# A change to a kernel

A Trainium2 kernel in raw Bass. Each change is traced through the code before it is run; then its result is given, and at the end why.

## The inputs

From the reference program:

~~~python
D_MODEL = 1024
BATCH = 1
SEQ = 256
DEPTH = 1
SSD_D_INNER = 1024
SSD_HEAD_DIM = 64
SSD_HEADS = SSD_D_INNER // SSD_HEAD_DIM
SSD_GROUPS = 2
SSD_STATE = 128
SSD_CONV = 4
SSD_CHUNK = 128
SSD_CONV_DIM = SSD_D_INNER + 2 * SSD_GROUPS * SSD_STATE
ATTN_HEAD_DIM = 128
ATTN_HEADS_PER_GROUP = 4
DILATED_GROUPS = ((128, 1), (512, 4), (2048, 16))
ATTN_HEADS = ATTN_HEADS_PER_GROUP * len(DILATED_GROUPS)
ATTN_WIDTH = ATTN_HEADS * ATTN_HEAD_DIM
ATTN_OUT_WIDTH = ATTN_HEADS_PER_GROUP * ATTN_HEAD_DIM
POOL_WINDOWS = (2, 4, 8, 16)
POOL_WIDTH = 1024
POOL_GROUP_WIDTH = POOL_WIDTH // len(POOL_WINDOWS)
N_BRANCHES = 3
D_FF = 4 * D_MODEL
EPS = 1e-6
IN_SIZES = (SSD_D_INNER, SSD_CONV_DIM, SSD_HEADS, ATTN_WIDTH, ATTN_WIDTH, ATTN_WIDTH, POOL_WIDTH, N_BRANCHES * D_MODEL)
IN_WIDTH = SSD_D_INNER + SSD_CONV_DIM + SSD_HEADS + 3 * ATTN_WIDTH + POOL_WIDTH + N_BRANCHES * D_MODEL
DEPTH_2 = 2
HEAD_DIM = 64
A_Q_HEADS = 8
A_KV_HEADS = 2
WINDOW = 128
N_BUCKETS = 32
def setup_inputs(seed=0):
    out = dict(first_inputs(seed))
    for name, value in second_inputs(seed + 1).items():
        if name != "x":
            out[name + "_2"] = value
    return out
def setup_inputs(seed=0):
    import zlib
    import numpy as np
    out = dict(_drawn_inputs(seed))
    spreads = {}
    factors = {'conv_b': 8.0,
     'd_skip': 6.009,
     'ssd_norm_w': 3.493,
     'q_norm_w': 7.292,
     'k_norm_w': 6.938,
     'pool_scale': 3.257,
     'rel_bias_2': 3.86,
     'norm_mix_w_2': 5.2,
     'norm_ffn_w_2': 6.277,
     'final_norm_w_2': 25.036,
     'attn_sinks_2': 48.611,
     'dn_norm_w_2': 8.0,
     'lru_conv_b_2': 39.894,
     'lru_gate_a_b_2': 200.0,
     'lru_gate_x_b_2': 64.0,
     'moe_router_b_2': 28.536}
    for name, (base, spread) in spreads.items():
        noise = np.random.default_rng([zlib.crc32(name.encode()), seed]).standard_normal(out[name].shape)
        drawn = base * np.exp(spread * noise) if base else spread * noise
        out[name] = jnp.asarray(drawn.astype(out[name].dtype))
    for name, factor in factors.items():
        out[name] = (out[name] * factor).astype(out[name].dtype)
    return out
~~~

## The kernel

This version passes the check below. Parts that the changes do not touch are left out, as marked.

~~~python
import math
from contextlib import ExitStack
import numpy as np
import concourse.bass as bass
from concourse import mybir
P = 128
F32 = mybir.dt.float32
F32R = mybir.dt.float32r
ACT = mybir.ActivationFunctionType
ALU = mybir.AluOpType
AX = mybir.AxisListType
D = 1024
S = 256
KT = D // P
# ... lines 15 to 35 left out
def constant_columns():
# ... lines 37 to 39 left out
    parts = {
        "ident": (k == m),
        "ones": np.ones((P, P)),
        "until": (k <= m),
        "after": (k > m),
# ... lines 45 to 86 left out
def row_plan():
# ... lines 88 to 101 left out
    return at, [sum(n for _, n in t) for t in tiles]
# ... lines 103 to 106 left out
LATER_STAGES = ("ff1", "ff2", "ffn", "ffn_down", "cd_xy", "cd_y", "cd_sc", "cd_out")
# ... lines 108 to 134 left out
def make_plan(w):
# ... lines 136 to 186 left out
    plan.add("cd_out", [([(0, rows_of(w["cd_w_out_2"][0], r, 4, 0, D))], 4, D, 2) for r in (0, 512, 1024)])
# ... lines 188 to 201 left out
    def __call__(self, ins, sem=None):
        sem = sem or self.step
# ... lines 204 to 206 left out
    def settle(self):
        self.eng.wait_ge(*self.last)
# ... lines 209 to 227 left out
LOUT, LRAW, LX, LY, LB, LR, LI, LA = 0, 3072, 5144, 7192, 9240, 12312, 14360, 16408
LH = LOUT
# ... lines 230 to 243 left out
def build(nc, w, consts_dram, const_at, out, scratch):
    with ExitStack() as ctx:
# ... lines 246 to 248 left out
        def sem(name):
            if name not in sems:
                sems[name] = ctx.enter_context(nc.semaphore(name))
            return sems[name]
        n_const = const_at["pool_first0"][0]
        n_early = const_at["slot_number"][0] + P
        consts = sb("consts", n_const)
# ... lines 256 to 262 left out
        small = sb("small", 640)
# ... lines 264 to 273 left out
        with ExitStack() as rounded:
            _, arena_split, ring_low, h_high = (
# ... lines 276 to 290 left out
        ps = ctx.enter_context(nc.psum_tensor("ps", [P, 8, 512], F32))
        A = alloc_views(arena_t)
        slab_a = A(SLAB_AT, 3, 2 * D)
        slab_b = slab[:].rearrange("p a n -> p (a n)").rearrange("p (a n) -> p a n", n=D)
        TABLES = {"pool": ("pool_first0", "dist00", POOL_AT), "dist": ("dist00", "bucket_line", DIST_AT)}
        def con(name):
            o, n = const_at[name]
            return consts[:, o:o + n]
        def table(name):
            first, _, at = TABLES[name[:4]]
# ... lines 301 to 313 left out
        ident, ones = con("ident"), con("ones")
# ... lines 315 to 330 left out
        def cd_tiles(x_, k0, k1):
            off = ((LR if k0 < KT else LOUT) + k0 * S) if x_ == 0 else (LX + k0 * S if k0 < KT else LRAW + 1032 + (k0 - KT) * S)
# ... lines 333 to 364 left out
        def _(sp):
            for t in range(TT):
                sp.dma_start(x[:, t, :], w["x"][0, t * P:(t + 1) * P, :]).then_inc(x_in, 16)
            sp.dma_start(consts[:, 0:n_early], consts_dram[:, 0:n_early]).then_inc(sem("consts_in"), 16)
# ... lines 369 to 378 left out
            for i, (pieces, kt, n, _) in enumerate(plan.chunks):
# ... lines 380 to 383 left out
                if i == RING:
                    sp.dma_start(consts[:, n_early:n_const], consts_dram[:, n_early:n_const]).then_inc(rows_in, 16)
# ... lines 386 to 432 left out
            sp.wait_ge(sem("vector2"), 6)
# ... lines 434 to 444 left out
        for i, (pieces, *_) in enumerate(plan.chunks):
# ... lines 446 to 452 left out
        def _(pool):
# ... lines 454 to 513 left out
            pool.wait_ge(sem("vector2"), 6)
# ... lines 515 to 528 left out
        def _(pe):
            def weights(name, c):
                i = plan.stage[name][0] + c
                pieces, kt, n, _ = plan.chunks[i]
# ... lines 533 to 548 left out
            def parts_of(name, c):
                i = plan.stage[name][0] + c
                n = plan.chunks[i][2]
                for q in plan.parts_of[i]:
                    _, k0, k1 = plan.parts[q]
                    _, high, low = split_views(q)
# ... lines 555 to 557 left out
            def feature_chunk(name, c, bank, first_of=None):
                for q, k0, k1, w_, last in parts_of(name, c):
                    tiles = w_[0].shape[2] // P
                    for x_, y_ in TERMS:
# ... lines 562 to 566 left out
                        for j in range(tiles):
                            for k in range(k0, k1):
                                end = last and (y_, k) == (1, k1 - 1) and (j % 2 == 1 or j == tiles - 1)
                                mm = pe.matmul(ps[:, bank + j // 2, (j % 2) * S:(j % 2 + 1) * S],
# ... lines 571 to 576 left out
            def token_part(name, c, i, outs, terms=TERMS):
                chunk = plan.stage[name][0] + c
                q = plan.parts_of[chunk][i]
                _, k0, k1 = plan.parts[q]
# ... lines 581 to 596 left out
            def token_chunk(name, c, bank):
                for i in range(4):
                    token_part(name, c, i, (ps[:, bank, :], ps[:, bank + 1, :]))
            def down_parts(name, n_chunks, lhs, ready, unit, by_token=None, between=None):
# ... lines 601 to 607 left out
                for c in range(n_chunks):
                    kept = []
                    size = plan.chunks[plan.stage[name][0] + c][1]
                    if by_token and c == 0:
                        for t in range(TT):
                            for k, (q, _, _, w_, last) in enumerate(parts_of(name, 0)):
# ... lines 614 to 625 left out
                    for q, k0, _, w_, last in parts_of(name, c):
                        pe.wait_ge(sem("low_part"), q + 1)
                        ready(n)
                        if c < n_chunks - 1 or k0 < size - 2:
# ... lines 630 to 632 left out
                            if last:
                                mm.then_inc(lin_done, 2 if name == "cd_out" else 1)
# ... lines 635 to 640 left out
                            kept.append((w_, n))
                        n += 1
                for t in range(TT):
                    for h in range(2):
                        for j, (w_, k) in enumerate(kept):
                            mm = terms(w_, k, t, h, False, j == 1)
                            if (t, h, j) == (1, 1, 0):
                                mm.then_inc(sem("part_done"), 1)
                                if between:
                                    between()
                        if t + h < 2:
                            mm.then_inc(sem("down_out"), 1)
                mm.then_inc(lin_done, 2 if name == "cd_out" else 1)
            def feature_pair(wt, j, bank, rhs=hT):
                tiles = min(2, wt.shape[2] // P - 2 * j)
                for i in range(tiles):
                    for k in range(KT):
                        mm = pe.matmul(ps[:, bank, i * S:(i + 1) * S], wt[:, k, (2 * j + i) * P:(2 * j + i + 1) * P],
                                       rhs[:, k, :], start=(k == 0), stop=(k == KT - 1))
                mm.then_inc(lin_done, 1)
            def turn_modulation(u):
                pe.wait_ge(sem("ada_ready"), u + 3)
                for j in range(2 * KT):
                    mm = pe.transpose(ps[:, j // 4, (j % 4) * P:(j % 4 + 1) * P], ada[:, j * P:(j + 1) * P], ident)
                mm.then_inc(sem("mod_summed"), 1)
            def modulation_columns(u):
                pe.wait_ge(sem("ada_ready"), u + 3)
                for j in range(2 * KT):
                    mm = pe.matmul(ps[:, 3, j:j + 1], ada[:, j * P:(j + 1) * P], ones[:, 0:1],
                                   start=True, stop=True)
                mm.then_inc(sem("mod_summed"), 1)
            def first_sums(h):
                pe.wait_ge(sem("ada_ready"), h + 1)
                for a in range(2):
                    for j in range(KT * a + 4 * h, KT * a + 4 * h + 4):
                        mm = pe.matmul(ps[:, 3 - h, j:j + 1], ada[:, j * P:(j + 1) * P], ones[:, 0:1], start=True, stop=True)
                mm.then_inc(sem("mod_summed"), 1)
            def modulation_gain(bank=2):
                for h in range(2):
                    mm = pe.matmul(ps[:, bank + h, :], ones, ada[:, 2 * D + h * 512:2 * D + (h + 1) * 512],
                                   start=True, stop=True)
                mm.then_inc(sem("mod_summed"), 1)
            def turn_token(u, t):
                src = A(XN_OF[u], TT, D)
                pe.wait_ge(sem("x_scaled"), TT * u + t + 1)
                for k in range(KT):
# ... lines 687 to 693 stand in the diff
                for t in range(TT):
                    turn_token(u, t)
            def bias_line(h):
                if h >= 2:
                    pe.wait_ge(sem("bias_line"), h - 1)
                pe.matmul(ps[:, 6 + h % 2, 0:383], A(LINE_LHS, 8, P)[0:33, h, :], A(BUCKET_AT, 383)[0:33, :],
                          start=True, stop=True).then_inc(sem("line_mm"), 1)
            pe.wait_ge(sem("operand_ready"), OPERAND_READY["line_lhs"])
            for h in range(4):
                bias_line(h)
            pe.wait_ge(rows_in, N_ROWS)
            for i, n in enumerate(row_n):
                mm = pe.transpose(ps[:, 2, i * P:i * P + n], A(ROWS_AT, 3, P)[0:n, i, :], ident[0:n, 0:n])
            mm.then_inc(sem("line_mm"), 1)
            turn_normed(0)
            first_sums(0)
            for h in range(4, 8):
                bias_line(h)
            pe.wait_ge(sem("cols_out"), len(row_n))
            first_sums(1)
            pe.wait_ge(sem("mod_taken"), 2)
            def qk_sums(c):
                pe.wait_ge(sem("qk_raw"), c + 1)
                if c:
                    pe.wait_ge(sem("qk_rstd"), c)
                for i in range(2):
                    mm = pe.matmul(ps[:, 4 + i, :], ones, A(QSQ[c % 2], 2, 512)[:, i, :], start=True, stop=True)
                mm.then_inc(sem("qk_ss"), 1)
            for c in range(6):
                if c >= 3:
                    pe.wait_ge(sem("qk_normed"), c - 2)
                feature_chunk("q" if c < 3 else "k", c % 3, QK_BANKS[c % 3], first_of=None if c else 0)
                if c:
                    qk_sums(c - 1)
            pe.wait_ge(sem("qk_normed"), 4)
            token_chunk("v", 0, 2)
            qk_sums(5)
            pe.wait_ge(sem("qk_normed"), 5)
            token_chunk("v", 1, 0)
            pe.wait_ge(sem("ada_ready"), 3)
            pe.wait_ge(sem("qk_normed"), 6)
            modulation_gain(6)
            pe.wait_ge(sem("vu_out"), 2)
            token_chunk("v", 2, 2)
            qT, kT, v = A(QT, HEADS, S), A(KTT, HEADS, S), A(VT, TT, HEADS * P)
            def attn_scores(i):
# ... lines 740 to 751 left out
            def attn_turn(i):
# ... lines 753 to 755 left out
                for b in range(3 * (i % 2 + 1)):
                    mm = pe.transpose(ps[:, 3 + b // 4, (b % 4) * P:(b % 4 + 1) * P],
                                      A(AP_, 2, 768)[:, i % 2, b * P:(b + 1) * P], ident)
# ... lines 759 to 802 left out
            for c in range(KT):
                g, bank, o = c // 2, 4 + c // 2, (c % 2) * S
                pe.matmul(ps[:, bank, o:o + P], u[:, 0, c * P:(c + 1) * P], table(f"pool_first{g}"), start=True, stop=True)
                pe.matmul(ps[:, bank, o + P:o + S], u[:, 0, c * P:(c + 1) * P], table(f"pool_prev{g}"),
                          start=True, stop=False)
                mm = pe.matmul(ps[:, bank, o + P:o + S], u[:, 1, c * P:(c + 1) * P], table(f"pool_same{g}"),
# ... lines 809 to 835 left out
            pe.matmul(ps[:, 5, 32:48], con("after"), dtA[:, 0, :], start=True, stop=True).then_inc(sem("product_done"), 1)
# ... lines 837 to 860 left out
            def turn_y(t):
                pe.wait_ge(sem("operand_ready"), OPERAND_READY[f"y_normed{t}"])
                for k in range(KT):
                    mm = pe.transpose(ps[:, 4 + 2 * t + k % 2, (k // 2) * P:(k // 2 + 1) * P],
                                      A(SRAW, TT, D)[:, t, k * P:(k + 1) * P], ident)
# ... lines 866 to 871 left out
            for t in range(TT):
                for c in range(KT):
                    mm = pe.transpose(ps[:, 4 + 2 * t + c // 4, (c % 4) * P:(c % 4 + 1) * P],
                                      xbcT[:, c, t * P:(t + 1) * P], ident)
# ... lines 876 to 878 left out
            for g in range(2):
                pe.transpose(ps[:, 0, g * P:(g + 1) * P], xbcT[:, 8 + g, 0:P], ident)
# ... lines 881 to 902 left out
            for b in range(8):
# ... lines 904 to 910 left out
                elif b < 7:
# ... lines 912 to 923 left out
            def turn_mix(t):
                pe.wait_ge(sem("gs_out"), 4)
                pe.wait_ge(sem("operand_ready"), OPERAND_READY[f"mix_done{t}"])
                for k in range(KT):
                    mm = pe.transpose(ps[:, 2 * t + k // 4, (k % 4) * P:(k % 4 + 1) * P],
                                      A(0, TT, D)[:, t, k * P:(k + 1) * P], ident)
# ... lines 930 to 950 left out
            for t in range(TT):
                for j in range(2):
# ... lines 953 to 961 left out
                    elif j == 0:
# ... lines 963 to 993 left out
            def window_turn(i):
# ... lines 995 to 1000 left out
                for b in range(4 * (t + 1)):
                    bank = 4 + par if t == 0 else 4 + b // 4
                    mm = pe.transpose(ps[:, bank, (b % 4) * P:(b % 4 + 1) * P], probs[:, par, b * P:(b + 1) * P], ident)
# ... lines 1004 to 1041 left out
            def decay_sums(b, bank):
                t, par = b // 2, b % 2
                pe.matmul(ps[:, bank, :], ident16, causal16.unsqueeze(1).broadcast_to([P, 4, P]), start=True, stop=False)
                for a in range(4):
                    c = t * 8 + 2 * a + par
                    mm = pe.matmul(ps[:, bank, a * P:(a + 1) * P], g16[:, c:c + 1].broadcast_to([P, P]), con("until64"),
                                   start=False, stop=(a == 3))
                mm.then_inc(sem("dn_seg"), 1)
            def pair_rows(cols_, rhs, bank):
                for a in range(4):
                    for t in range(TT):
                        o = (a % 2) * S + t * P
                        for par in range(2):
                            c = 8 * t + 2 * a + par
                            mm = pe.matmul(ps[64 * par:64 * par + 64, bank + a // 2, o:o + P],
# ... lines 1057 to 1064 left out
            def turn_kv(c0, bank):
                for t in range(TT):
                    for c in range(4):
                        mm = pe.transpose(ps[:, bank + t, c * P:(c + 1) * P], qkvT[:, c0 + c, t * P:(t + 1) * P], ident)
# ... lines 1069 to 1071 left out
            def pair_products(t):
                tok = slice(t * P, (t + 1) * P)
                for a in range(4):
                    for par in range(2):
                        lo, bank = 64 * par, 4 - 4 * par
                        mm = pe.matmul(ps[:, bank + a // 2, (a % 2) * S:(a % 2 + 1) * S], quads[lo:lo + 64, 1, a, tok],
# ... lines 1078 to 1082 left out
            def turn_inverse(l, b):
# ... lines 1084 to 1086 left out
                for a in range(4):
                    sl = slice(a * P, (a + 1) * P)
                    mm = pe.transpose(ps[:, U_BANK[b], sl], TTr[:, b, sl], ident)
                mm.then_inc(sem("dn_turn"), 1)
            pe.wait_ge(sem("l2_ln"), 1)
            pair_rows(beta16, ident, 4)
# ... lines 1093 to 1212 left out
            for t in range(TT):
# ... lines 1214 to 1217 left out
                for c in range(4):
                    mm = pe.transpose(ps[:, (2, 0)[t], c * P:(c + 1) * P], o_[:, t, c * P:(c + 1) * P], ident)
# ... lines 1220 to 1225 left out
                        mm = pe.matmul(ps[:, 4 + 2 * t + h, :], abT[:, 4 + k, t * P:(t + 1) * P],
                                       wt[:, k, h * 512:(h + 1) * 512], start=False, stop=(k == 3))
                    if t + h < 2:
                        mm.then_inc(sem("down_out"), 1)
            mm.then_inc(lin_done, 1)
            turn_normed(3)
            for c in range(6):
                for kind in range(2):
                    if c >= 1:
                        pe.wait_ge(sem("sw_silu") if kind == 0 else sem("sw_product"), 2 * c)
                    if (c, kind) == (0, 1):
                        pe.wait_ge(sem("gain_out"), 3)
                    feature_chunk("ffn", 2 * c + kind, 2 * kind if c + kind else 6, first_of=None if c + kind else 3)
            sw_hidden = halves(FH, 22)
            down_parts("ffn_down", 6, lambda x_, k: sw_hidden[x_][:, k, :], lambda k: pe.wait_ge(sem("pair_split"), PAIRS0["sw"] + k // 2 + 1), 4)
            turn_normed(4)
            xcc = A(LX, KT, S)
            def lru_product(at, g0):
                wt = A(at, KT, P)
                pe.wait_ge(sem("tables_in"), 64)
                for g in range(g0, g0 + 4):
                    if g >= 4:
                        pe.wait_ge(sem("lru_gate"), 2 * (g - 3))
                    else:
                        pe.wait_ge(sem("vector2"), 1 + g // 2)
                    for i in range(2):
                        n = 2 * (g % 4) + i
                        mm = pe.matmul(ps[:, 4 + g % 4, i * S:(i + 1) * S], wt[:, n, :], xcc[:, n, :],
                                       start=True, stop=True)
                    mm.then_inc(sem("product_done"), 1)
            for c in range(7):
                if c >= 2:
                    pe.wait_ge(sem("cd_out1"), 2 * c - 2)
                if c == 3:
                    lru_product(LRU_A, 0)
                if c == 4:
                    lru_product(LRU_X, 4)
                if c == 1:
                    pe.wait_ge(sem("gain_out"), 4)
                name, first = (("cd_xy", 0), ("cd_y", 3), ("cd_sc", 4))[(c >= 3) + (c >= 4)]
                feature_chunk(name, c - first, 2 * (c % 2) if c else 6, first_of=None if c else 4)
            pe.wait_ge(sem("lru_gate"), 16)
            down_parts("cd_out", 3, cd_tile, lambda k: pe.wait_ge(sem("pair_split"), PAIRS0["cd"] + k // 2 + 1), 5)
            pe.wait_ge(sem("mod_taken"), 7)
            modulation_gain()
            turn_token(5, 0)
# ... lines 1272 to 1282 stand in the diff
            pe.matmul(ps[:, 1, 8:16], ones, mask[:, 0, :], start=True, stop=False)
            pe.matmul(ps[:, 1, 8:16], con("until"), mask[:, 1, :], start=False, stop=True).then_inc(sem("routed"), 1)
            pe.matmul(ps[:, 7, 0:8], ones, mask[:, 0, :], start=True, stop=False)
            pe.matmul(ps[:, 7, 0:8], ones, mask[:, 1, :], start=False, stop=True).then_inc(sem("routed"), 1)
            xn, hidden = A(XN, TT, D), A(EH, 2, 512)
            select = A(ESEL, TT, P)
            def gather(done):
                for k in range(KT):
                    for t in range(TT):
                        mm = pe.matmul(ps[:, k // 4, (k % 4) * P:(k % 4 + 1) * P], xn[:, t, k * P:(k + 1) * P],
                                       select[:, t, :], start=(t == 0), stop=(t == TT - 1))
                    if k % 4 == 3:
                        mm.then_inc(done, 1)
            def turn_hidden(i, f):
                pe.wait_ge(sem("moe_hidden"), i * GU + (f + 1))
                for j in range(4):
                    mm = pe.transpose(ps[:, 6 + f % 2, j * P:(j + 1) * P], hidden[:, f % 2, j * P:(j + 1) * P], ident)
                mm.then_inc(sem("hidden_turned"), 1)
            def number_tokens():
                for t in range(TT):
                    mm = pe.matmul(ps[:, 4, 0:1], select[:, t, :], con("token_number")[:, t:t + 1], start=(t == 0),
                                   stop=(t == TT - 1))
                mm.then_inc(sem("routed"), 1)
            def turn_fetched():
                for k in range(KT):
                    mm = pe.transpose(ps[:, k // 4, (k % 4) * P:(k % 4 + 1) * P], xn[:, 0, k * P:(k + 1) * P], ident)
                mm.then_inc(sem("gathered"), 1)
            pe.wait_ge(sem("selected"), 1)
            gather(sem("gathered"))
            pe.wait_ge(sem("vector2"), 6)
            pe.wait_ge(sem("gain_out"), 5)
            n_rounds = pe.value_load(rounds[0:1, 0:1], min_val=EXPERTS, max_val=ROUNDS)
            with pe.Fori(0, n_rounds) as i:
                def split_product(m, n, banks, acts, k0, k_tiles, start, stop):
                    high, low = (a.rearrange("p (k n) -> p k n", n=n) for a in half_of(m)[1:])
                    pe.wait_ge(sem("high_ready"), i * E_STEPS + (m + 1))
                    for h, bank in enumerate(banks):
                        for k in range(k_tiles):
                            for x_ in range(2):
                                pe.matmul(ps[:, bank, :], acts[:, x_, k0 + k, :], high[:, k, h * 512:(h + 1) * 512],
                                          start=(start and k + x_ == 0), stop=False)
                    pe.wait_ge(sem("low_ready"), i * E_STEPS + (m + 1))
                    for h, bank in enumerate(banks):
                        for k in range(k_tiles):
                            mm = pe.matmul(ps[:, bank, :], acts[:, 0, k0 + k, :], low[:, k, h * 512:(h + 1) * 512],
                                           start=False, stop=(stop and k == k_tiles - 1))
                    return mm
# ... lines 1330 to 1357 left out
        def _(act):
            L = Lane(act, sem("act_step"))
            eps = con("eps")
            def f(o, i, fn, s=None, **kw):
                L(nc.scalar.activation(o, i, fn, **kw), s)
# ... lines 1363 to 1370 left out
            def root_table():
                f(small[:, 630:631], eps, ACT.Sqrt)
            def half_squares(u, t, h):
# ... lines 1374 to 1379 left out
                else:
                    f(root, ss, ACT.Sqrt, sem("norm_root"), bias=root, scale=1.0 / D)
# ... lines 1382 to 1389 left out
            def h_high(u, r):
                two = slice(2 * r, 2 * r + 2)
                copy(h_split[0][:, two, :], A(H_OF[u], KT, S)[:, two, :], sem("h_high"))
# ... lines 1393 to 1416 left out
            def feed(i, a=0, b=4):
                for q in plan.parts_of[i][a:b]:
                    if q == plan.parts_of[i][0]:
                        act.wait_ge(w_landed[i % RING], landed_at[i])
                    if q >= HIGHS:
                        name, n = plan.released(q - HIGHS)
                        act.wait_ge(sem(name), n)
                    whole, high, _ = split_views(q)
                    copy(high, whole, sem("high_part"))
# ... lines 1426 to 1522 left out
            def gate_out(name, c, j, bank, s):
                for t in range(TT):
                    act.wait_ge(lin_done, lin0(name) + 2 * c + t + 1)
                    f(gate[:, t, j * 512:(j + 1) * 512], ps[:, bank + t, :], ACT.Sigmoid, s)
# ... lines 1527 to 1552 left out
            copy(ssd_ident16, ident)
# ... lines 1554 to 1594 left out
            def z_silu(c, t, bank):
                act.wait_ge(lin_done, lin0("z") + 2 * c + t + 1)
                f(z_[:, t, c * 512:(c + 1) * 512], ps[:, bank, :], ACT.Silu, sem("z_out"))
# ... lines 1598 to 1650 left out
            f(small[:, 308:312], small[:, 304:308], ACT.Sqrt, sem("y_act"), bias=eps, scale=1.0 / 512)
# ... lines 1652 to 1677 left out
            ff1, ff2, ffn, ffn_down, cd_xy, cd_y, cd_sc, cd_out = (plan.stage[name][0] for name in LATER_STAGES)
            cd_chunks = [cd_xy, cd_xy + 1, cd_xy + 2, cd_y, cd_sc, cd_sc + 1, cd_sc + 2, cd_out]
# ... lines 1680 to 1700 left out
            copy(ident16, ident)
# ... lines 1702 to 1763 left out
            def decays(b, bank):
                t, par = b // 2, b % 2
                act.wait_ge(sem("dn_seg"), b + 1)
                for a in range(4):
                    c = SNGC + 8 * t + 2 * a + par
                    f(A(DDEC + 512 * b, 512)[:, a * P:(a + 1) * P], ps[:, bank, a * P:(a + 1) * P], ACT.Exp,
# ... lines 1770 to 1825 left out
            for ci in range(4):
# ... lines 1827 to 1831 left out
                if ci % 2:
# ... lines 1833 to 1835 left out
                    f(small[:, 448 + 8 * t:456 + 8 * t], small[:, 432 + 8 * t:440 + 8 * t], ACT.Sqrt, sem("dn_oroot"),
# ... lines 1837 to 1845 left out
                for j in range(2 if c < 5 else 1):
                    act.wait_ge(lin_done, lin0("ffn") + 4 * c + j + 1)
                    g = 2 * c + j
                    if g >= 4:
                        act.wait_ge(sem("sw_product"), g - 3)
                    f(A(FT, 4, 512)[:, g % 4, :], ps[:, j if c else 6 + j, :], ACT.Silu, sem("sw_silu"))
                feed(ffn + 2 * c + 1, 3)
                feed(ffn + 2 * c + 2, 0, 3)
                if c:
                    sw_high(c - 1)
                feed(ffn + 2 * c + 2, 3)
            sw_high(5)
            for c in range(1, 6):
                feed(ffn_down + c)
                if c == 4:
                    act.wait_ge(sem("softplus_in"), 5)
                    f(small[:, 128:136], small[:, 96:104], ACT.Exp, sem("softplus_fn"), scale=-1.0)
                    act.wait_ge(sem("softplus_in"), 6)
                    f(small[:, 192:200], small[:, 160:168], ACT.Ln, sem("softplus_fn"))
            feed(cd_xy, 0, 2)
            norm_stage(4)
            feed(cd_xy, 2)
            raw = A(LRAW, 8, 259)
            def lru_sigmoid(name, ns):
                for n in ns:
                    act.wait_ge(sem("product_done"), PRODUCT_DONE[f"{name}{n // 2}"])
                    f(A(LR if name == "lru_a" else LI, KT, S)[:, n, :],
                      ps[:, 4 + n // 2, (n % 2) * S:(n % 2 + 1) * S], ACT.Sigmoid, sem("lru_gate"),
                      bias=col("lru_gate_a_b_2" if name == "lru_a" else "lru_gate_x_b_2", n))
            def cd_high(n, src, k):
                act.wait_ge(sem("cd_product"), n)
                copy(cd_tiles(0, k, k + 2), src, sem("pair_cast"))
            for c in range(7):
                after = cd_chunks[c + 1]
                if c == 3:
                    lru_sigmoid("lru_a", range(8))
                if c == 4:
                    L.settle()
                    for n in range(KT):
                        f(A(LA, KT, S)[:, n, :], A(LR, KT, S)[:, n, :], ACT.Exp, sem("scalar2") if n == KT - 1 else None,
                          scale=small[:, 408 + n:409 + n])
                    feed(after, 0, 1)
                    for n in range(KT):
                        f(A(LH, KT, S)[:, n, :], A(LR, KT, S)[:, n, :], ACT.Tanh, scale=small[:, 408 + n:409 + n])
                    L.settle()
                    f(A(LR, KT * S), A(LA, KT * S), ACT.Square, sem("scalar2"))
                    feed(after, 1, 2)
# ... lines 1893 to 1906 stand in the diff
                    two = ps[:, g % 4 if c else 6 + g, :].rearrange("p (a b) -> p a b", a=2)
                    if g < 4:
                        if g == 0:
                            copy(raw[:, :, 0:3], con("causal_neg")[:, P - 1:P].unsqueeze(2).broadcast_to([P, 8, 3]))
                        copy(raw[:, 2 * g:2 * g + 2, 3:259], two)
                        L.settle()
                        for n in (2 * g, 2 * g + 1):
                            f(A(LX, KT, S)[:, n, :], raw[:, n, 0:S], ACT.Identity, sem("cd_out1") if n % 2 else None,
                              scale=col("lru_conv_w_2", n), bias=col("lru_conv_b_2", n))
                    elif g < 8:
                        f(A(LY, KT, S)[:, 2 * g - 8:2 * g - 6, :], two, ACT.Gelu_apprx_tanh, sem("cd_out1"))
# ... lines 1918 to 1925 stand in the diff
            feed(cd_out + 2)
            norm_stage(5)
            act.wait_ge(sem("x_scaled"), TT * 6)
            act.dma_start(token_rows.rearrange("(t p) n -> p t n", p=P), A(XN, TT, D)).then_inc(sem("rows_moved"), 16)
            act.wait_ge(sem("vector2"), 5)
            for t in range(TT):
                f(small[:, 500 + t:501 + t], small[:, 502 + t:503 + t], ACT.Exp, sem("scalar2"))
            def gathered_high(n):
                act.wait_ge(sem("gathered_ready"), n)
                nc.scalar.copy(tokens_hl[:, 0], A(EG, KT, P)).then_inc(sem("tokens_high"), 1)
            def modulated(n, k):
                act.wait_ge(sem("gathered"), n)
                nc.scalar.activation(A(EG, KT, P)[:, k, :], ps[:, 0, k * P:(k + 1) * P], ACT.Identity,
                                     scale=shift[:, 1, k:k + 1], bias=shift[:, 1, KT + k:KT + k + 1])
            def store_output(block, copied):
                act.wait_ge(sem("expert_out"), copied)
                act.dma_start(expert_rows[bass.ds(block * P, P), :], A(EY, D)).then_inc(sem("rows_moved"), 16)
            act.wait_ge(sem("vector2"), 6)
            n_rounds = act.value_load(rounds[0:1, 0:1], min_val=EXPERTS, max_val=ROUNDS)
            act.wait_ge(sem("rows_moved"), 32)
            act.dma_start(A(FROW, D), w["final_norm_w_2"].rearrange("(a n) -> a n", a=1).broadcast_to([P, D])
                          ).then_inc(sem("rows_moved"), 16)
            with act.Fori(0, n_rounds) as i:
                for m in range(E_STEPS):
                    whole, high, _ = half_of(m)
                    p = half_at(m)
                    landed = (16 * uses[p // 2] if half_landed[p] is w_landed[min(p // 2, RING - 1)] else 0)
                    act.wait_ge(half_landed[p], i * (16 * ROUND_USES) + (landed + 16 * (m // HALVES + 1)))
                    act.wait_ge(lin_done, i * E_STEPS + (plan.steps + m - 2))
                    nc.scalar.copy(high, whole).then_inc(sem("high_ready"), 1)
                    if m == 3:
                        store_output(i, i * 2 + 2)
                    if m >= 4 and m % 4 == 0 and m <= 4 * GU:
                        c = m // 4 - 1
                        if c >= 2:
                            act.wait_ge(sem("moe_hidden"), i * GU + (c - 1))
                        nc.scalar.activation(A(ES, 2, 512)[:, c % 2, :], ps[:, c % 2, :], ACT.Silu
                                             ).then_inc(sem("moe_silu"), 1)
                    if m >= 10 and m % 4 == 2 and m < 10 + 4 * GU:
                        c = (m - 10) // 4
                        act.wait_ge(sem("hidden_turned"), i * GU + (c + 1))
                        nc.scalar.copy(hidden_hl[:, 0, 4 * c:4 * c + 4, :].rearrange("p a b -> p (a b)"), ps[:, 6 + c % 2, :]
                                       ).then_inc(sem("hidden_copied"), 1)
                    if 33 <= m < 37:
                        modulated(i + 3, m - 33)
                    if m == 37:
# ... lines 1972 to 1975 left out
            f(small[:, 630:631], eps, ACT.Sqrt, sem("scalar2"))
            for t in range(TT):
# ... lines 1978 to 1980 left out
                f(small[:, 632 + t:633 + t], small[:, 626 + t:627 + t], ACT.Sqrt, sem("norm_root"), bias=eps, scale=1.0 / D)
        @block.vector
        def _(dve):
            L = Lane(dve, sem("dve_step"))
            L.count[sem("operand_ready").name] = OPERAND_READY["line_lhs"]
            V = nc.vector
            def tt(o, a, b, op, s=None):
                L(V.tensor_tensor(o, a, b, op), s)
# ... lines 1989 to 2066 left out
            def h_lows(u, pairs):
                for r in pairs:
                    dve.wait_ge(sem("h_high"), 4 * SPLIT_UNITS.index(u) + r + 1)
                    two = slice(2 * r, 2 * r + 2)
                    tt(h_split[1][:, two, :], A(H_OF[u], KT, S)[:, two, :], h_split[0][:, two, :].bitcast(F32),
                       ALU.subtract, sem("h_low"))
            def feed(i, a=0, b=4):
                for q in plan.parts_of[i][a:b]:
                    dve.wait_ge(sem("high_part"), q + 1)
                    whole, high, low = split_views(q)
                    tt(low, whole, high.bitcast(F32), ALU.subtract, sem("low_part"))
# ... lines 2078 to 2418 left out
            ff1, ff2, ffn, ffn_down, cd_xy, cd_y, cd_sc, cd_out = (plan.stage[name][0] for name in LATER_STAGES)
            cd_chunks = [cd_xy, cd_xy + 1, cd_xy + 2, cd_y, cd_sc, cd_sc + 1, cd_sc + 2, cd_out]
# ... lines 2421 to 2555 left out
            def masked_pair(b):
                bank = 4 - 4 * (b % 2)
                dve.wait_ge(sem("dn_mm"), b + 1)
                dve.wait_ge(sem("dn_dec"), b + 1)
                tt(LQ[b].rearrange("p a b n -> p a b n"), ps[:, bank:bank + 2, :].rearrange("p x (a b n) -> p (x a) b n", a=2, b=2),
                   A(DDEC + 512 * b, 4, P).unsqueeze(2).broadcast_to([P, 4, 2, P]), ALU.mult, sem("dn_lq"))
            def first_inverse(b):
# ... lines 2563 to 2565 left out
                tt(quad(T_[:, b, :]), quad(T_[:, b, :]), ident.unsqueeze(1).broadcast_to([P, 4, P]), ALU.add, sem("dn_tt"))
# ... lines 2567 to 2577 left out
            for l in range(1, len(LEVELS)):
# ... lines 2579 to 2588 left out
                elif l < 4:
# ... lines 2590 to 2625 left out
                        tt(St, Sg, ps[:, 2, 0:256], ALU.add, sem("dn_S"))
                if ci == 2:
                    gate_out(0)
            gate_out(1)
            for t in range(TT):
                dve.wait_ge(sem("ob_turned"), t + 1)
                ts(A(DOUT, 8, S)[:, 4:8, t * P:(t + 1) * P], quad(ps[:, (2, 0)[t], :]), col("dn_norm_w_2"), ALU.mult,
                   s=sem("ob_out"))
            feed(ffn)
            modulation_take(3, col("norm_ffn_w_2", 0, 8))
            residual(3, A(10240, TT, D), lin0("ab_out") + 2)
            fp = A(FP, 4, 512)
            for c in range(6):
                feed(ffn + 2 * c + 1)
                feed(ffn + 2 * c + 2, 0, 3)
                if c:
                    for g in (2 * c - 2, 2 * c - 1):
                        hidden_low("sw", g, fp[:, g % 4, :])
                for j in range(2 if c < 5 else 1):
                    g = 2 * c + j
                    dve.wait_ge(sem("sw_silu"), g + 1)
                    dve.wait_ge(lin_done, lin0("ffn") + (4 * c + 2 + j + 1 if c < 5 else 4 * c + 2))
                    tt(fp[:, g % 4, :], A(FT, 4, 512)[:, g % 4, :], ps[:, 2 + j, :], ALU.mult, sem("sw_product"))
                feed(ffn + 2 * c + 2, 3)
                for j in range(min(3 * c, 2 * c + 4), min(3 * c + 3, 2 * c + 6)):
                    slab_add(4, j)
            slabs_end()
            hidden_low("sw", 10, fp[:, 2, :])
            for c in range(1, 6):
                feed(ffn_down + c)
                if c == 1:
                    modulation_take(4, col("norm_mix_w_2", 8, 8))
                if c == 4:
                    ts(small[:, 400:408], col("lru_lambda_2", 0, 8), -1.0, ALU.mult)
                    softplus(small[:, 400:408], 8, small[:, 408:416])
                    ts(small[:, 408:416], small[:, 408:416], -8.0, ALU.mult)
                if 2 <= c < 5:
                    slab_add(5, 2 * c - 4)
                    slab_add(5, 2 * c - 3)
            residual(4, A(0, TT, D), lin0("ffn_down") + 6, cd_xy, (0, 1))
            feed(cd_xy, 2)
            slab_add(5, 6)
            raw, xcc = A(LRAW, 8, 259), A(LX, KT, S)
            def conv_tile(c):
                dve.wait_ge(sem("cd_out1"), c // 2 + 1)
                for j in range(1, 4):
                    L.settle()
# ... lines 2673 to 2682 stand in the diff
                    feed(after, 0, 2)
                    dve.wait_ge(sem("scalar2"), 2)
                    stt(Rf, Rf, 1.0, Hf, ALU.add, ALU.mult)
                    feed(after, 2, 3)
                    L.settle()
# ... lines 2688 to 2732 stand in the diff
                cd_low(i + 5, flat(yd[:, 2 * i:2 * i + 2, :]), 8 + 2 * i)
            feed(cd_out + 2)
            modulation_take(5, col("norm_ffn_w_2", 8, 8))
            residual(5, A(LI, TT, D), lin0("cd_out") + 6)
            dve.wait_ge(sem("routed"), 1)
            lg = small[:, 504:520].rearrange("p (t e) -> p t e", t=2)
            eq = small[:, 520:536].rearrange("p (t e) -> p t e", t=2)
            rank = con("eight_down").unsqueeze(1).broadcast_to([P, 2, 8])
            pick = [small[:, 536 + 16 * i:552 + 16 * i].rearrange("p (t e) -> p t e", t=2) for i in range(2)]
            top, best = [small[:, 568 + 2 * i:570 + 2 * i] for i in range(2)], small[:, 572:574]
            tt(lg, ps[:, 6, 0:16].rearrange("p (t e) -> p t e", t=2),
               spr("moe_router_b_2").unsqueeze(1).broadcast_to([P, 2, 8]), ALU.add)
            L.settle()
            for i in range(2):
                L(V.tensor_reduce(top[i], lg, AX.X, ALU.max))
                L.settle()
                for t in range(TT):
                    stt(eq[:, t, :], lg[:, t, :], top[i][:, t:t + 1], con("eight_down"), ALU.is_equal, ALU.mult)
                L.settle()
                L(V.tensor_reduce(best, eq, AX.X, ALU.max))
                L.settle()
                tt(pick[i], eq, best.unsqueeze(2).broadcast_to([P, 2, 8]), ALU.is_equal)
                L.settle()
                if i == 0:
                    stt(lg, pick[0], 2.0 * NEG, lg, ALU.mult, ALU.add)
                    L.settle()
            mask = A(MO, TT, EXPERTS)
            tt(mask, pick[0], pick[1], ALU.add, sem("vector2"))
            tt(small[:, 502:504], top[1], top[0], ALU.subtract, sem("vector2"))
            L(V.memset(slot_of[:, :, ROUNDS:], -1.0))
            dve.wait_ge(sem("routed"), 2)
            ranks = ps[:, 1, 0:16].rearrange("p (t e) -> p t e", t=2)
            tt(lg, ranks, mask, ALU.mult)
            L.settle()
            for r in range(TT):
                ts(slot_of[:, :, r * EXPERTS:(r + 1) * EXPERTS], lg, -1.0 - P * r, ALU.add)
            L.settle()
            select = A(ESEL, TT, P)
            def build_selection(i):
                for t in range(TT):
                    ins = V.tensor_scalar(select[:, t, :], con("slot_number"), slot_of[:, t, bass.ds(i, 1)], None,
                                          ALU.is_equal)
                return ins
            build_selection(0).then_inc(sem("selected"), 1)
            dve.wait_ge(sem("routed"), 3)
            L(V.tensor_reduce(best[:, 0:1], ps[:, 7, 0:8], AX.X, ALU.max))
# ... lines 2779 to 2800 left out
            L(V.memset(small[:, 638:639], 0.0), sem("vector2"))
# ... lines 2802 to 2892 left out
def program(nc, shapes):
    w = {n: nc.dram_tensor(f"in_{n}", shapes[n], F32, kind="ExternalInput").ap() for n in _INS}
    consts, at = constant_columns()
    consts_dram = nc.dram_tensor("in_consts", consts.shape, F32, kind="ExternalInput").ap()
# ... lines 2897 to 2899 left out
    return consts
# ... lines 2901 to 2908 left out
~~~

## The check

Each version is built for the chip and then run in the instruction-level simulator with its race detector on. The run must end, and the outputs must be finite and agree with the reference within bounds. A version can fail by a data race, a semaphore race, a deadlock, NaN or inf, wrong values, a read of memory that it has not written, or a refusal by the build. The simulator fills memory that was never written with NaN and refuses most reads of bytes that still belong to an earlier tile.

## Change 1, to the kernel above

~~~diff
--- before.py
+++ after.py
@@ -687,7 +687,12 @@
                     mm = pe.transpose(ps[:, 4 * t + k % 2, (k // 2) * P:(k // 2 + 1) * P], src[:, t, k * P:(k + 1) * P],
                                       ident)
                 mm.then_inc(sem("h_turned"), 1)
+            def stay_awake(bank, n):
+                for _ in range(n):
+                    pe.matmul(ps[:, bank, :], ident, consts[:, 0:512], start=True, stop=True)
             def turn_normed(u):
+                if u == 4:
+                    stay_awake(0, 2)
                 if u and u not in SUMS_AT:
                     pe.wait_ge(sem("mod_taken"), u + 2)
                     modulation_gain()
@@ -1272,11 +1277,13 @@
             for t in range(TT):
                 for k in range(KT):
                     if (t, k) == (0, 4):
+                        stay_awake(7, 2)
                         turn_token(5, 1)
                     h_ready(5, t, k)
                     mm = pe.matmul(ps[:, 6, t * 8:(t + 1) * 8], hT[:, k, t * P:(t + 1) * P], router[:, k, :],
                                    start=(k == 0), stop=(k == KT - 1))
             mm.then_inc(sem("routed"), 1)
+            stay_awake(7, 2)
             pe.wait_ge(sem("vector2"), 4)
             mask = A(MO, TT, EXPERTS)
             pe.matmul(ps[:, 1, 0:8], con("until"), mask[:, 0, :], start=True, stop=True)
@@ -1893,14 +1900,16 @@
                     lru_sigmoid("lru_x", range(4))
                     feed(after, 2, 3)
                     lru_sigmoid("lru_x", range(4, 8))
+                elif c == 5:
+                    act.wait_ge(sem("vector2"), 3)
+                    f(A(LR, KT * S), A(LR, KT * S), ACT.Sqrt, sem("scalar2"))
+                    feed(after, 0, 3)
+                elif c == 6:
+                    for i in range(3):
+                        feed(after, i, i + 1)
+                        cd_high(i + 1, A(LH + 512 * i, 512), 2 * i)
                 else:
                     feed(after, 0, 3)
-                if c == 5:
-                    act.wait_ge(sem("vector2"), 3)
-                    f(A(LR, KT * S), A(LR, KT * S), ACT.Sqrt, sem("scalar2"))
-                if c == 6:
-                    for i in range(2):
-                        cd_high(i + 1, A(LH + 512 * i, 512), 2 * i)
                 for j in range(2):
                     g = 2 * c + j
                     act.wait_ge(lin_done, plan.chunks[cd_chunks[c]][3] - 1 + j)
@@ -1918,8 +1927,7 @@
                     else:
                         copy(A(LB, 12, S)[:, 2 * g - 16:2 * g - 14, :], two, sem("cd_out1"))
                 feed(after, 3)
-            for i in range(2, 4):
-                cd_high(i + 1, A(LH + 512 * i, 512), 2 * i)
+            cd_high(4, A(LH + 1536, 512), 6)
             feed(cd_out + 1)
             for i in range(2):
                 cd_high(5, A(LB + 2048 + 512 * i, 512), 8 + 2 * i)
@@ -2673,10 +2681,17 @@
                     stt(xcc[:, c, :], raw[:, c, j:j + S], col("lru_conv_w_2", 8 * j + c), xcc[:, c, :], ALU.mult, ALU.add)
             R, I_, Aa, H = (A(o, KT, S) for o in (LR, LI, LA, LH))
             If, Hf, Rf, Af = (A(o, KT * S) for o in (LI, LH, LR, LA))
-            slab_at = (7, 9, 9, 9, 12, 12, 12, 13)
+            slab_at = (7, 9, 9, 11, 13, 13, 13, 14)
             def cd_low(n, src, k):
                 dve.wait_ge(sem("pair_cast"), PAIRS0["cd"] + n)
                 tt(cd_tiles(1, k, k + 2), src, cd_tiles(0, k, k + 2).bitcast(F32), ALU.subtract, sem("pair_split"))
+            def scan_pair(i):
+                L.settle()
+                for n in (2 * i, 2 * i + 1):
+                    L(V.tensor_tensor_scan(H[:, n, :], Aa[:, n, :], I_[:, n, :], 0.0, ALU.mult, ALU.add))
+                L.settle()
+                two = A(LH + 512 * i, 512)
+                tt(two, two, A(LY + 512 * i, 512), ALU.mult, sem("cd_product"))
             for c in range(7):
                 after = cd_chunks[c + 1]
                 if c == 4:
@@ -2688,45 +2703,44 @@
                     ts(Rf, Rf, -1.0, ALU.mult, 0.0, ALU.max, s=sem("vector2"))
                     dve.wait_ge(sem("lru_gate"), 16)
                     tt(If, If, A(LX, KT * S), ALU.mult)
-                else:
-                    feed(after, 0, 3)
-                if c in (1, 2):
-                    for tile in range(4 * c - 4, 4 * c):
-                        conv_tile(tile)
-                    L.settle()
-                    L(V.memset(small[:, 638:639], 0.0), sem("vector2"))
-                if c == 5:
+                    feed(after, 3)
+                elif c == 5:
                     dve.wait_ge(sem("scalar2"), 3)
                     L.settle()
                     tt(If, If, Rf, ALU.mult)
-                    for i in range(4):
+                    for i in range(3):
+                        scan_pair(i)
+                        feed(after, i, i + 1)
+                    feed(after, 3)
+                    cd_low(1, A(LH, 512), 0)
+                    feed(cd_out, 0, 1)
+                    scan_pair(3)
+                elif c == 6:
+                    for i in range(1, 4):
+                        feed(after, i, i + 1)
+                        cd_low(i + 1, A(LH + 512 * i, 512), 2 * i)
+                else:
+                    if c in (1, 2):
+                        for tile in range(4 * c - 4, 4 * c):
+                            conv_tile(tile)
                         L.settle()
-                        for n in (2 * i, 2 * i + 1):
-                            L(V.tensor_tensor_scan(H[:, n, :], Aa[:, n, :], I_[:, n, :], 0.0, ALU.mult, ALU.add))
-                        L.settle()
-                        two = A(LH + 512 * i, 512)
-                        tt(two, two, A(LY + 512 * i, 512), ALU.mult, sem("cd_product"))
-                if c == 6:
-                    for i in range(2):
-                        cd_low(i + 1, A(LH + 512 * i, 512), 2 * i)
-                feed(after, 3)
+                        L(V.memset(small[:, 638:639], 0.0), sem("vector2"))
+                    feed(after)
                 for j in range(slab_at[c], slab_at[c + 1]):
                     slab_add(5, j)
-            for i in range(2, 4):
-                cd_low(i + 1, A(LH + 512 * i, 512), 2 * i)
             dve.wait_ge(sem("cd_out1"), 14)
             B3 = A(LB, 12, S)
             pad = A(LRAW, 4, 258)
             L.settle()
             L(V.memset(pad[:, :, 0:2], 0.0))
             tt(pad[:, :, 2:258], B3[:, 4:8, :], B3[:, 8:12, :], ALU.mult)
-            L.settle()
+            feed(cd_out + 1, 0, 1)
             yd = B3[:, 8:12, :]
             conv(pad, yd, 3, "sconv_w_2", 4, 4)
-            L.settle()
+            feed(cd_out + 1, 1, 2)
             tt(yd, yd, B3[:, 0:4, :], ALU.mult, sem("cd_product"))
-            feed(cd_out + 1)
-            for j in range(13, 16):
+            feed(cd_out + 1, 2)
+            for j in range(14, 16):
                 slab_add(5, j)
             slabs_end()
             for i in range(2):
~~~

### Trace

1. Hunks in order.
 - PE: new `stay_awake(bank, n)` runs `ident` against `consts[:, 0:512]` into a whole PSUM bank. It is called on bank 0 at `turn_normed(4)`, on bank 7 at `(t, k) == (0, 4)`, and on bank 7 after the router.
 - ACT: at c=5 the Sqrt moves before `feed(after, 0, 3)`. At c=6 three `cd_high` calls interleave with feed, and `cd_high(4)` follows the loop.
 - DVE: `slab_at` changes and `scan_pair` is new. Scans interleave with feeds at c=5, and `cd_low(1)` and `feed(cd_out, 0, 1)` move into c=5. c=6 handles i=1..3.
 - DVE tail: two `L.settle()` calls around `conv(pad, yd, ...)` become `feed(cd_out + 1, 0, 1)` and `feed(cd_out + 1, 1, 2)`.

2. `stay_awake` operands. `ident` is [128,128] fp32, the moving operand is 512 columns, and the output is 512 fp32, exactly one 2 KiB bank. The first table entries are `ident`, `ones`, `until`, `after`, 4 × 128 = 512 columns. They are loaded at the start and PE has long read `ident`. Legal and written.

3. Does bank 0 still have a reader at `turn_normed(4)`? Its last feature writer is ffn chunk c=5, kind 0, read by the ACT Silu for g=10. `down_parts("ffn_down")` waits on `pair_split` up to the last pair, which follows `hidden_low("sw", 10, ...)`, the product and that Silu. `modulation_take(4)` stands on DVE before `feed(ffn_down + 2)`, and PE has waited on the `low_part` of those later parts. Bank 0 is free.

4. Does bank 7 still have a reader at (0,4)? cd_out leaves its outputs in banks 4..7, and bank 7 is token 1, half 1. PE has passed `x_scaled` for token 0 and `h_ready(5, 0, 0..3)`, but not token 1's `x_scaled`. The body of `residual` is left out. The old router already writes bank 6, token 1's half 0, at (0,0) under the same waits. That supports token 1's half 0 read being behind those waits, but half 1 is not shown. This stays a minor open risk. The third call follows `turn_token(5, 1)`, so bank 7's residual read is behind it; the later `ps[:, 7, 0:8]` writes are PE's own, the first with start=True.

5. Can the feeds deadlock? `cd_chunks[6]` is cd_sc+2 and `cd_chunks[7]` is cd_out.
 - c=4: DVE now feeds parts 0-1, 2 and 3 of cd_sc+1 inside its branch, still in part order.
 - c=5: ACT waits `vector2` 3 (set by DVE at c=4), does the Sqrt giving `scalar2` 3, then feeds cd_sc+2 parts 0..2. DVE waits `scalar2` 3, runs scan 0, part 0, scan 1, part 1, scan 2, part 2, then part 3. ACT issues part 3 after the chunk 5 copies; PE chunk 5 needs only the cd_sc+1 lows already fed.
 - DVE then waits `pair_cast` +1. ACT at c=6 feeds cd_out part 0 and runs `cd_high(1)`, which needs `cd_product` 1 from scan 0, already done. A release that part 0 needs comes from PE on earlier parts, whose lows are fed by then.
 - DVE feeds cd_out part 0, then scan 3. ACT's `cd_high(2)` and `cd_high(3)` need products 2 and 3, both earlier. `cd_high(4)` needs product 4 from scan 3. DVE at c=6 takes parts 1, 2, 3 and lows 2, 3, 4. No cycle, and high and low parts stay in matching order.

6. Do the earlier `cd_low` and `cd_high` overwrite live data? `cd_high(1)` writes LR+0..511 after `cd_product` 1, which follows `tt(If, If, Rf, ...)`, the last reader of LR. `cd_low(1)` writes LX+0..511. PE's product reads of LX ended before `lru_gate` 16, which DVE waited for, and DVE's own read is at c=4. `scan_pair(3)` touches LH+1536..2047, LA, LI and LY only. Clean.

7. Slab counts: 7 to 9 at c=1 (7, 8), 9, 10 at c=2, 11, 12 at c=3, none at c=4 and c=5, 13 at c=6, then 14 and 15 in the tail. Indices 7..15 appear once each.

8. Are the scans still fenced? `scan_pair` opens with `L.settle()`, runs two scans, settles, then multiplies. After a feed, settle waits on the feed's `low_part`, a later instruction of the same queue. Fenced.

9. The tail. Old: `tt(pad[:, :, 2:258], ...)`, `L.settle()`, `conv(pad, yd, ...)`, `L.settle()`, `tt(yd, yd, B3[:, 0:4, :], ...)`. New: each settle is replaced by one feed part, that is `dve.wait_ge(sem("high_part"), q + 1)` and one subtract. Does that wait order DVE's own writes? `high_part` is raised by ACT's copy of a weight part, and ACT's feed of cd_out+1 waits for weights and PE releases, neither of which depends on the pad product or on conv's output. So conv's last write of `yd` and the read in `tt(yd, yd, ...)` are joined only by queue position with one subtract between.

10. Does queue position suffice? The Trainium skill, on VectorE, states that the DRAIN does not make a same-engine read-after-write safe and that a semaphore is the rule; it also records that one intervening op removed the stale read in the measured case. That is an observation about stale data, not an ordering edge. The kernel itself settles even with a feed between: `stt(Rf, ...)`, `feed(after, 2, 3)`, `L.settle()`. The body of `conv` is left out; a settle at its start would cover `pad`, but covering `yd` would need one at its end too, and the old explicit settles on both sides suggest it has neither.

11. Weighing. The feed reordering, the buffers and bank 0 close. Bank 7 at (0,4) leans on an unseen residual order. The strongest finding is the pair of removed settles, unordered on every schedule: the write and read of `yd` (and of `pad`) have no printed semaphore wait between them. The forecast is a race reported there, with a pass possible if `conv` fences itself.

Verdict before the run: it fails with a data race (chance of passing: 42 in 100).

### Result

The version failed with a data race.

~~~text
RaceCondition: Single-core race (core 0)
READ(arena) without proper synchronization with prior op WRITE(arena) which is DVE instruction #1050, but this READ is only synchronized with DVE instructions through #1049.
Prior Instruction I-13803 : DVE TensorScalarPtr wait:S[dve_step]>=323 out=[dt.float32@arena_set+12056:[[19480, 128], [1, 256]]] in=[dt.float32@arena_set+3848:[[19480, 128], [1, 256]], dt.float32@cols_set+299:[[384, 128], [1, 1]], dt.float32@arena_set+12056:[[19480, 128], [1, 256]]] op0=AluOpType.mult reverse0=False op1=AluOpType.add reverse1=False apply_transpose=False is_tensor_scalar_addr=False is_scalar_tensor_tensor=True is_tensor_tensor_scan=False negate_second_output=False  update:S[dve_step]++1
Current Instruction I-13806 : DVE TensorTensor out=[dt.float32@arena_set+11288:[[19480, 128], [1, 1024]]] in=[dt.float32@arena_set+11288:[[19480, 128], [1, 1024]], dt.float32@arena_set+9240:[[19480, 128], [1, 1024]]] op=AluOpType.mult  update:S[cd_product]++1
~~~

## Trying a fix

Steps 9 and 10 found it: prior I-13803, DVE #1050, writes `yd`'s last tile (12056 = 11288 + 768); I-13806, `tt(yd, yd, B3[:, 0:4, :], ...)`, reads 11288 onward, synchronized only through #1049. `feed(cd_out + 1, 1, 2)` replaced the settle; a wait on DVE's own completion must return.

~~~diff
--- before.py
+++ after.py
@@ -2739,4 +2739,5 @@
             conv(pad, yd, 3, "sconv_w_2", 4, 4)
             feed(cd_out + 1, 1, 2)
+            L.settle()
             tt(yd, yd, B3[:, 0:4, :], ALU.mult, sem("cd_product"))
             feed(cd_out + 1, 2)
~~~

The settle waits for the feed's `low_part`, a later DVE completion than #1050, as in the older order `stt(Rf, ...)`, `feed(after, 2, 3)`, `L.settle()`. It adds no semaphore count and cannot deadlock. The pad read came earlier and was not reported, so `conv` likely settles at its start. What remains is PE's write to bank 7 at `(t, k) == (0, 4)`, against a residual read that rests on left-out lines. A pass is likely. Chance of passing: 82 in 100.

The patched version passed the check.

The run confirms that the restored settle closes the reported race, in the simulator only, since the patched version was not run on a chip. It is a cure: the wait covers conv's last write. It gives up only the multiply's unwaited start behind the feed's subtract; the feed keeps its new place. That `conv` settles at its start was a guess at left-out lines. The bank 7 calls were not tested alone.

## Why change 1 failed

The rule behind the message: on VectorE a read after a write by the same engine needs, between the two, an explicit drain or a wait that covers the write. Before the change, the second `L.settle()` gave one.

The Trainium skill, on VectorE, says that the DRAIN does not make such a read safe, but that one intervening DVE op removed the measured staleness. The feed's subtract intervenes here, so harm on a chip is unclear.

The trace in hindsight. Step 9 decided it: `high_part` does not depend on conv, so `yd` is joined "only by queue position".

Step 11's "the pair of removed settles, unordered on every schedule" is false for `pad`: the patched version restores only the settle after conv and passes. Step 10's "suggest it has neither" was a guess about left-out lines; the pass points to a fence inside conv before its first read of `pad`.

Step 7's "7 to 9 at c=1 (7, 8)" is false: `slab_at[0]` = 7 and `slab_at[1]` = 9, so 7 and 8 fall at c=0, and c=1 (9 to 9) adds none. The rest of that count holds.

Step 4's bank 7 doubt rested on left-out lines. The patched version has the same call and passes in the simulator.

To carry over. When a settle between two instructions of one engine is replaced by other work, check whether that work's waits depend on the earlier write; a wait on another engine's unrelated semaphore does not order the pair.
